# A change to a kernel

A Trainium2 kernel in Tile for eight cores. Each change is traced through the code before it is run; then its result is given, and at the end why.

## The inputs

From the reference program:

~~~python
D_MODEL = 2048
BATCH = 1
SEQ = 256
DEPTH = 1
HEAD_DIM = 128
A_HEADS = 8
DIL_PATTERNS = ((128, 1), (512, 4), (2048, 16))
B_Q_HEADS = 8
B_KV_HEADS = 2
GRID_W = 64
ROPE_THETA = 10000.0
Q_BLOCK = 128
NORM_EPS = 1e-6
PEER_HEADS = 8
PEER_N_KEYS = 128
PEER_N_EXPERTS = PEER_N_KEYS * PEER_N_KEYS
PEER_QUERY_DIM = 256
PEER_TOPK = 16
TOKEN_BLOCK = 128
A_WIDTH = A_HEADS * HEAD_DIM
B_Q_WIDTH = B_Q_HEADS * HEAD_DIM
B_KV_WIDTH = B_KV_HEADS * HEAD_DIM
MIX_WIDTH = A_WIDTH + B_Q_WIDTH
IN_COLS = 3 * A_WIDTH + B_Q_WIDTH + 2 * B_KV_WIDTH
kernel_name = "hybrid_dilated_gqa_peer_encoder"
_drawn_inputs = setup_float32
def setup_float32(seed: int = 0) -> dict:
    key = jax.random.key(0)
    ks = jax.random.split(key, 12)
    f32 = jnp.float32
    x = jax.random.normal(ks[0], (BATCH, SEQ, D_MODEL), f32)
    norm1_g = 1.0 + 0.02 * jax.random.normal(ks[1], (DEPTH, D_MODEL), f32)
    w_in = jax.random.normal(ks[2], (DEPTH, D_MODEL, IN_COLS), f32) * D_MODEL ** -0.5
    q_norm_g = 1.0 + 0.02 * jax.random.normal(ks[3], (DEPTH, HEAD_DIM), f32)
    k_norm_g = 1.0 + 0.02 * jax.random.normal(ks[4], (DEPTH, HEAD_DIM), f32)
    w_out = jax.random.normal(ks[5], (DEPTH, MIX_WIDTH, D_MODEL), f32) * MIX_WIDTH ** -0.5
    norm2_g = 1.0 + 0.02 * jax.random.normal(ks[6], (DEPTH, D_MODEL), f32)
    peer_w_query = jax.random.normal(ks[7], (DEPTH, D_MODEL, PEER_HEADS * PEER_QUERY_DIM), f32) * D_MODEL ** -0.5
    peer_sub_keys = jax.random.normal(ks[8], (DEPTH, PEER_HEADS, 2, PEER_N_KEYS, PEER_QUERY_DIM // 2), f32) * (PEER_QUERY_DIM // 2) ** -0.5
    peer_u = jax.random.normal(ks[9], (DEPTH, PEER_N_EXPERTS, D_MODEL), f32) * D_MODEL ** -0.5
    peer_v = jax.random.normal(ks[10], (DEPTH, PEER_N_EXPERTS, D_MODEL), f32) * PEER_HEADS ** -0.5
    final_norm_g = 1.0 + 0.02 * jax.random.normal(ks[11], (D_MODEL,), f32)
    return {"x": x, "norm1_g": norm1_g, "w_in": w_in, "q_norm_g": q_norm_g,
            "k_norm_g": k_norm_g, "w_out": w_out, "norm2_g": norm2_g,
            "peer_w_query": peer_w_query, "peer_sub_keys": peer_sub_keys,
            "peer_u": peer_u, "peer_v": peer_v, "final_norm_g": final_norm_g}
def setup_float32(seed=0):
    import zlib
    import numpy as np
    out = dict(_drawn_inputs(seed))
    spreads = {}
    factors = {'norm1_g': 3.409,
     'q_norm_g': 7.441,
     'k_norm_g': 8.0,
     'final_norm_g': 8.462,
     'norm2_g': 7.006}
    for name, (base, spread) in spreads.items():
        noise = np.random.default_rng([zlib.crc32(name.encode()), seed]).standard_normal(out[name].shape)
        drawn = base * np.exp(spread * noise) if base else spread * noise
        out[name] = __import__('jax').numpy.asarray(drawn.astype(out[name].dtype))
    for name, factor in factors.items():
        out[name] = (out[name] * factor).astype(out[name].dtype)
    return out
def setup_inputs():
    return {k: jnp.asarray(v).astype(jnp.bfloat16) for k, v in setup_float32(0).items()}
~~~

## The kernel

This version passes the check below.

~~~python
import math
import ml_dtypes
import numpy as np
import concourse.bass as bass
from concourse import mybir
BF = mybir.dt.bfloat16
F32 = mybir.dt.float32
I32 = mybir.dt.int32
U32 = mybir.dt.uint32
A = mybir.AluOpType
AF = mybir.ActivationFunctionType
AX = mybir.AxisListType
G = [list(range(8))]
KB = 1024
EPS = 1e-6
SC = 128 ** -0.5
def input_shard_spec():
    return {
        "peer_u": (None, ("core_a", "core_b", "hbm"), None),
        "peer_v": (None, ("core_a", "core_b", "hbm"), None),
    }
def _consts():
    i = np.arange(128)
    ident = np.eye(128)
    iota = np.tile(i[None, :], (128, 1))
    mask = (i[:, None] % 32 == i[None, :] % 32).astype(np.float32)
    sel = [(i[None, :] == 2 * i[:, None] + j - 128 * h).astype(np.float32) for h in range(2) for j in range(2)]
    cb = np.concatenate([ident, iota, mask] + sel, axis=1).astype(ml_dtypes.bfloat16)
    t = np.arange(256, dtype=np.float32)
    inv = (10000.0 ** (-np.arange(0, 64, 2, dtype=np.float32) / 64)).astype(np.float32)
    ang = np.concatenate([np.floor(t / 64)[:, None] * inv, (t % 64)[:, None] * inv], axis=-1).astype(np.float32)
    c2 = np.repeat(np.cos(ang), 2, axis=1)
    s = np.sin(ang)
    s2 = np.stack([-s, s], axis=-1).reshape(256, 128)
    rope = np.stack([c2, s2], axis=1).reshape(2, 128, 2, 128).transpose(1, 2, 0, 3)
    rope = np.ascontiguousarray(rope.reshape(128, 512), dtype=np.float32)
    d = np.abs(np.arange(256)[:, None] - np.arange(256)[None, :])
    m = (d <= 64).astype(np.float64) + ((d % 4 == 0) & (d <= 256)) + ((d % 16 == 0) & (d <= 1024))
    lm = np.where(m > 0, np.log(np.maximum(m, 1)), -1e30)
    bias = np.stack([lm - 2.0 ** -(h + 1.0) * d for h in range(8)])
    bias = bias.reshape(8, 2, 128, 256).transpose(0, 2, 1, 3).reshape(8, 128, 512).astype(np.float32)
    codes = []
    for p0_, p1_, nq in SEG:
        for p in range(p0_, p1_):
            codes += [p * 16 + q for q in range(nq)]
    codes = np.tile(np.array(codes, dtype=np.int32)[None, :], (128, 1))
    return cb, rope, np.ascontiguousarray(bias), np.ascontiguousarray(codes)
SEG = ((0, 1, 16), (1, 2, 8), (2, 4, 5), (4, 8, 3), (8, 16, 1))
MAN = {mybir.EngineType.PE, mybir.EngineType.DVE, mybir.EngineType.Activation}
NC = sum((b - a) * n for a, b, n in SEG)
def exchange(tc, out, in_, stream=None, **kw):
    with tc.collective(replica_groups=G, shared_outs=[out], sems=1, stream=stream) as cc:
        (r,) = cc.sems
        n = cc.remote_dma_broadcast_einops(out, in_, remote_sem=r, **kw)
        cc.wait_inc(r, n, acquire=[out])
def kernel(tc, ins, outs):
    nc = tc.nc
    out = outs[0]
    pid = nc.partition_id()
    cb_np, rope_np, bias_np, codes_np = _consts()
    cb_d = nc.inline_tensor(cb_np, name="c_cb")
    rope_d = nc.inline_tensor(rope_np, name="c_rope")
    bias_d = nc.inline_tensor(bias_np, name="c_bias")
    codes_d = nc.inline_tensor(codes_np, name="c_codes")
    with tc.sbuf_pool(name="big", bufs=1) as big, tc.sbuf_pool(name="sm", bufs=1) as sm, tc.psum_pool(name="ps", bufs=8) as pp:
        def ps(shape=(128, 512), dt=F32):
            return pp.tile(list(shape), dt, name="ps", tag="ps")
        def at(kb, shape, dt, name):
            return big.tile(list(shape), dt, name=name, offset=int(kb * KB))
        def st(shape, dt, name):
            return sm.tile(list(shape), dt, name=name)
        UT = [at(4 * i, [128, 8, 128, 2], BF, f"ut{i}") for i in range(16)]
        xt = [at(128 + 4 * t, [128, 2048], BF, f"x{t}") for t in range(2)]
        xhi = at(136, [128, 16, 256], BF, "xhi")
        xlo = at(144, [128, 16, 256], BF, "xlo")
        wkv = at(62, [128, 16, 64], BF, "wkv")
        wqb = at(58, [128, 16, 128], BF, "wqb")
        wka = at(54, [128, 16, 128], BF, "wka")
        wqa = at(50, [128, 16, 128], BF, "wqa")
        wva = at(46, [128, 16, 128], BF, "wva")
        rope = at(44, [128, 2, 2, 128], F32, "rope")
        gq = at(37, [128, 128], BF, "gq")
        gk = at(37.25, [128, 128], BF, "gk")
        tq = at(40, [128, 2, 2, 128], F32, "tq")
        tk = at(38, [128, 2, 2, 128], F32, "tk")
        kvs = at(37.5, [128, 2, 64], F32, "kvs")
        kvr = at(33, [128, 8, 2, 64], F32, "kvr")
        qkB = at(30, [128, 2, 2, 128], F32, "qkB")
        xs = at(29, [128, 2, 256], BF, "xs")
        bias = at(26, [128, 2, 256], F32, "bias")
        skn = at(25, [128, 2, 128], BF, "skn")
        gst = at(160, [128, 8, 16, 32], BF, "gst")
        wo = at(152, [128, 2, 8, 256], BF, "wo")
        wq = at(160, [128, 8, 2, 256], BF, "wq")
        x1t = at(168, [128, 8, 2, 256], BF, "x1t")
        cb = st([128, 7, 128], BF, "cb")
        g1n = st([16, 128], BF, "g1n")
        g2c = st([128, 2], BF, "g2c")
        def dep(x, y, sync=True):
            c = mybir.DependencyClass.Sync if sync else mybir.DependencyClass.NoSync
            tc.add_manual_dep(x.ins, y.ins.name, mybir.DependencyInfo(c, mybir.DependencyReason.DATA), reason="order")
        cbv = cb_d[:].rearrange("p (a b) -> p a b", a=7)
        nc.scalar.dma_start(out=cb[:, 0:1], in_=cbv[:, 0:1])
        nc.scalar.dma_start(out=g1n[:], in_=ins["norm1_g"][0].rearrange("(k p) -> k p", p=128))
        wi = ins["w_in"][0].rearrange("(k p) c -> p k c", p=128)
        kvc = 4096 + (pid // 4) * 128 + ((pid % 4) // 2) * 256 + (pid % 2) * 64
        for h in range(2):
            for t in range(2):
                nc.sync.dma_start(out=xt[t][:, 1024 * h:1024 * h + 1024], in_=ins["x"][0, 128 * t:128 * t + 128, 1024 * h:1024 * h + 1024])
            for k in range(2 * h, 2 * h + 2):
                nc.sync.dma_start(out=wkv[:, 4 * k:4 * k + 4], in_=wi[:, 4 * k:4 * k + 4, bass.ds(kvc, 64)])
        def load_w(w, c0):
            for h in range(4):
                nc.sync.dma_start(out=w[:, 4 * h:4 * h + 4], in_=wi[:, 4 * h:4 * h + 4, bass.ds(pid * 128 + c0, 128)])
        load_w(wqb, 3072)
        load_w(wka, 1024)
        load_w(wqa, 0)
        nc.scalar.dma_start(out=gq[:], in_=ins["q_norm_g"][0].partition_broadcast(128))
        nc.scalar.dma_start(out=gk[:], in_=ins["k_norm_g"][0].partition_broadcast(128))
        nc.scalar.dma_start(out=g2c[:], in_=ins["norm2_g"][0, bass.ds(pid * 256, 256)].rearrange("(m j) -> m j", j=2))
        nc.sync.dma_start(out=rope[:], in_=rope_d[:].rearrange("p (a b c) -> p a b c", a=2, b=2))
        load_w(wva, 2048)
        nc.sync.dma_start(out=bias[:], in_=bias_d[bass.ds(pid, 1)].rearrange("a p (b c) -> (a p) b c", b=2))
        for t in range(2):
            nc.sync.dma_start(out=xs[:, t], in_=ins["x"][0, 128 * t:128 * t + 128, bass.ds(pid * 256, 256)])
        wov = ins["w_out"][0].rearrange("(a R p) c -> p a R c", a=2, R=8)
        for a in (1, 0):
            for h in range(2):
                nc.sync.dma_start(out=wo[:, a, 4 * h:4 * h + 4], in_=wov[:, a, 4 * h:4 * h + 4, bass.ds(pid * 256, 256)])
        nc.sync.dma_start(out=skn[:], in_=ins["peer_sub_keys"][0, bass.ds(pid, 1)].rearrange("a c n d -> n (a c) d"))
        wqv = ins["peer_w_query"][0].rearrange("(R q i j) c -> R q i j c", R=8, q=8, i=16)
        for q in range(8):
            nc.sync.dma_start(out=wq[:, q], in_=wqv[:, q, :, :, bass.ds(pid * 256, 256)])
        nc.sync.dma_start(out=cb[:, 1:7], in_=cbv[:, 1:7])
        def load_u(i, gate=None):
            u = at(64 + 4 * i, [128, 4, 512], BF, f"u{i}")
            ul = ins["peer_u"][0, 128 * i:128 * i + 128].rearrange("(c el) (a f) -> el a c f", el=32, a=4)
            for a in range(4):
                d = nc.sync.dma_start(out=u[32 * a:32 * a + 32], in_=ul[:, a])
                if gate is not None:
                    dep(d, gate)
            return u
        def trans_u(i, u):
            uu = u[:].rearrange("p c f -> p (c f)").bitcast(U32).rearrange("p (c b q i) -> p q c b i", c=4, b=2, q=8)
            nc.vector.transpose(out=UT[i][:].rearrange("p q e j -> p (q e j)").bitcast(U32).rearrange("p (q c e) -> p q c e", q=8, c=4), in_=uu)
        us = [load_u(i) for i in range(3)]
        idb = cb[:, 0]
        idf = st([128, 128], F32, "idf")
        nc.vector.tensor_copy(out=idf[:], in_=idb)
        ones = st([128, 128], F32, "ones")
        nc.vector.memset(ones[:], 1.0)
        onb = st([128, 1], BF, "onb")
        nc.vector.memset(onb[:], 1.0)
        nhalf = st([128, 4], F32, "nhalf")
        nc.vector.memset(nhalf[:], -0.5)
        def rstd_of(ss, n, name, w=2):
            m = st([128, w], F32, name + "m")
            nc.gpsimd.tensor_scalar(out=m[:], in0=ss, scalar1=1.0 / n, scalar2=EPS, op0=A.mult, op1=A.add)
            r = st([128, w], F32, name)
            nc.gpsimd.tensor_tensor(out=r[:], in0=m[:], in1=nhalf[:, 0:w], op=A.pow)
            return r
        def rowcast(col, name):
            dg = at(24, [128, 2, 128], F32, name + "d") if name == "r1b" else st([128, 2, 128], F32, name + "d")
            p = ps()
            for t in range(2):
                nc.vector.tensor_scalar(out=dg[:, t], in0=idf[:], scalar1=col[:, t:t + 1], scalar2=None, op0=A.mult)
                nc.tensor.matmul(p[:, 128 * t:128 * t + 128], lhsT=ones[:], rhs=dg[:, t], start=True, stop=True)
            r = at(42, [128, 256], F32, name) if name == "r1b" else st([128, 256], F32, name)
            nc.scalar.copy(out=r[:], in_=p[:, 0:256])
            return r
        ss1 = st([128, 2], F32, "ss1")
        sqj = at(20, [128, 2048], BF, "sqj")
        g1 = st([128, 16], F32, "g1")
        dm = st([128, 4], F32, "dm")
        pkv = [ps(), ps()]
        pqb = [ps(), ps()]
        def pt_hi(p, w, n, k):
            for t in range(2):
                nc.tensor.matmul(p[t][:, 0:n], lhsT=xhi[:, k, 128 * t:128 * t + 128], rhs=w[:, k], start=k == 0, stop=False)
        def pt_lo(p, w, n, k):
            for t in range(2):
                nc.tensor.matmul(p[t][:, 0:n], lhsT=xlo[:, k, 128 * t:128 * t + 128], rhs=w[:, k], start=False, stop=k == 15)
        with tc.manual_schedule(engines=MAN):
            nc.scalar.activation(out=dm[:], in_=nhalf[:], func=AF.Exp)
            g1p = ps((128, 16), BF)
            nc.tensor.transpose(g1p[:], g1n[:], idb[0:16, 0:16])
            nc.vector.tensor_copy(out=g1[:], in_=g1p[:])
            for kk in range(8):
                p = ps((128, 2, 2, 128), BF)
                for k in range(2):
                    for t in range(2):
                        c = (2 * kk + k) * 128
                        nc.tensor.transpose(p[:, k, t], xt[t][:, c:c + 128], idb)
                for k in range(2):
                    kc = 2 * kk + k
                    nc.scalar.activation(out=xhi[:, kc], in_=p[:, k].rearrange("p t n -> p (t n)"), func=AF.Copy, scale=g1[:, kc:kc + 1])
                for k in range(2):
                    kc = 2 * kk + k
                    nc.vector.scalar_tensor_tensor(out=xlo[:, kc], in0=p[:, k].rearrange("p t n -> p (t n)"), scalar=g1[:, kc:kc + 1], in1=xhi[:, kc], op0=A.mult, op1=A.subtract)
                if kk >= 3:
                    for k in (2 * kk - 6, 2 * kk - 5):
                        pt_hi(pkv, wkv, 64, k)
            for k in range(10, 16):
                pt_hi(pkv, wkv, 64, k)
            for k in range(16):
                pt_hi(pqb, wqb, 128, k)
            for k in range(16):
                pt_lo(pkv, wkv, 64, k)
            for t in range(2):
                nc.scalar.activation(out=sqj[:], in_=xt[t][:], func=AF.Square, accum_out=ss1[:, t:t + 1])
            for t in range(2):
                nc.vector.tensor_copy(out=kvs[:, t], in_=pkv[t][:, 0:64])
            for k in range(16):
                pt_lo(pqb, wqb, 128, k)
        r1 = rstd_of(ss1[:], 2048, "r1")
        exchange(tc, kvr[:], kvs[:], stream="kv", repeat="R p a f -> S p R a f")
        for tab, g in ((tq, gq), (tk, gk)):
            nc.gpsimd.tensor_tensor(out=tab[:, 0], in0=rope[:, 0], in1=g[:].unsqueeze(1).to_broadcast([128, 2, 128]), op=A.mult)
            for e in range(2):
                nc.gpsimd.tensor_tensor(out=tab[:, 1, :, e::2], in0=rope[:, 1, :, e::2], in1=g[:, 1 - e::2].unsqueeze(1).to_broadcast([128, 2, 64]), op=A.mult)
        def hd_pass(p, w, x, first, last):
            for k in range(16):
                nc.tensor.matmul(p[:, 0:256], lhsT=w[:, k], rhs=x[:, k], start=first and k == 0, stop=last and k == 15)
        sqs = st([128, 128], BF, "sqs")
        qkT = [None, None]
        def rope_norm(i, tab):
            ropd = at(18 + i, [128, 2, 128], F32, f"ropd{i}")
            rop2 = at(16 + i, [128, 2, 128], F32, f"rop2{i}")
            ssq = st([128, 2], F32, f"ssq{i}")
            for t in range(2):
                nc.scalar.activation(out=sqs[:], in_=qkB[:, i, t], func=AF.Square, accum_out=ssq[:, t:t + 1])
            rn = rstd_of(ssq[:], 128, f"rn{i}")
            for e in range(2):
                nc.vector.tensor_tensor(out=rop2[:, :, e::2], in0=qkB[:, i, :, 1 - e::2], in1=tab[:, 1, :, e::2], op=A.mult)
            nc.vector.tensor_tensor(out=ropd[:], in0=qkB[:, i], in1=tab[:, 0], op=A.mult)
            nc.vector.tensor_tensor(out=ropd[:], in0=ropd[:], in1=rop2[:], op=A.add)
            for t in range(2):
                nc.vector.tensor_scalar(out=ropd[:, t], in0=ropd[:, t], scalar1=rn[:, t:t + 1], scalar2=SC if i == 0 else None, op0=A.mult, **({"op1": A.mult} if i == 0 else {}))
            return ropd
        def rope_tr(i, ropd):
            p = ps()
            for t in range(2):
                nc.tensor.transpose(p[:, 128 * t:128 * t + 128], ropd[:, t], idf[:])
            qt = at(22 + i, [128, 256], F32, f"bT{i}")
            nc.scalar.copy(out=qt[:], in_=p[:, 0:256])
            qkT[i] = qt
        mixr = []
        def bias_mm(s):
            for t in range(2):
                nc.tensor.matmul(s[:, 256 * t:256 * t + 256], lhsT=idf[:], rhs=bias[:, t], start=t == 0, stop=False, skip_group_check=True)
        def scores(s, qT, kT, first):
            for t in range(2):
                nc.tensor.matmul(s[:, 256 * t:256 * t + 256], lhsT=qT[:, 128 * t:128 * t + 128], rhs=kT[:], start=first, stop=True, skip_group_check=True)
        def softmax_a(a, s):
            name = "AB"[a]
            mx = st([128, 2], F32, "mx" + name)
            pe = at(47, [128, 2, 256], BF, "peA") if a == 0 else at(20, [128, 2, 256], BF, "peB")
            sm_ = st([128, 2], F32, "sm" + name)
            for t in range(2):
                sv = s[:, 256 * t:256 * t + 256]
                nc.vector.tensor_reduce(out=mx[:, t:t + 1], in_=sv, axis=AX.X, op=A.max, negate=True)
                nc.scalar.activation(out=pe[:, t], in_=sv, func=AF.Exp, bias=mx[:, t:t + 1], scale=1.0, accum_out=sm_[:, t:t + 1])
            return pe, sm_
        def softmax_b(a, pe, sm_):
            rc = st([128, 2], F32, "rc" + "AB"[a])
            for t in range(2):
                nc.vector.reciprocal(out=rc[:, t:t + 1], in_=sm_[:, t:t + 1])
                nc.vector.tensor_scalar(out=pe[:, t], in0=pe[:, t], scalar1=rc[:, t:t + 1], scalar2=None, op0=A.mult)
        def tr_p(a, pe):
            p = ps((128, 2, 256), BF)
            for t in range(2):
                for kt in range(2):
                    nc.tensor.transpose(p[:, kt, 128 * t:128 * t + 128], pe[:, t, 128 * kt:128 * kt + 128], idb)
            pT = at(48, [128, 2, 256], BF, "pTA") if a == 0 else at(21, [128, 2, 256], BF, "pTB")
            nc.vector.tensor_copy(out=pT[:], in_=p[:])
            return pT
        def attend(a, pT, v):
            name = "AB"[a]
            o = ps()
            for kt in range(2):
                nc.tensor.matmul(o[:, 0:256], lhsT=v[:, kt], rhs=pT[:, kt], start=kt == 0, stop=kt == 1)
            mo = st([128, 256], BF, "mo" + name)
            g = nc.scalar.copy(out=mo[:], in_=o[:, 0:256])
            mr = at(136 + 4 * a, [128, 8, 256], BF, "mr" + name)
            exchange(tc, mr[:], mo[:], stream="m" + name, repeat="R p t -> S p R t")
            mixr.append((a, mr))
            return g
        b4 = (pid // 4) * 4
        vb = st([128, 2, 128], BF, "vb")
        kaT = at(28, [128, 256], F32, "kaT")
        qaT = at(32, [128, 256], F32, "qaT")
        va = st([128, 2, 128], BF, "va")
        with tc.manual_schedule(engines=MAN):
            for t in range(2):
                nc.vector.tensor_scalar(out=qkB[:, 0, t], in0=pqb[t][:, 0:128], scalar1=r1[:, t:t + 1], scalar2=None, op0=A.mult)
            r1b = rowcast(r1, "r1b")
            rdq = rope_norm(0, tq)
            pka = ps()
            hd_pass(pka, wka, xhi, True, False)
            hd_pass(pka, wka, xlo, False, True)
            rope_tr(0, rdq)
            nc.vector.scalar_tensor_tensor(out=kaT[:], in0=pka[:, 0:256], scalar=SC, in1=r1b[:], op0=A.mult, op1=A.mult)
            pqa = ps()
            hd_pass(pqa, wqa, xhi, True, False)
            for t in range(2):
                nc.vector.tensor_scalar(out=qkB[:, 1, t].rearrange("p (s f) -> p s f", s=2), in0=kvr[:, bass.ds(b4, 2), t], scalar1=r1[:, t:t + 1], scalar2=None, op0=A.mult)
            rdk = rope_norm(1, tk)
            for t in range(2):
                nc.gpsimd.tensor_scalar(out=vb[:, t].rearrange("p (s f) -> p s f", s=2), in0=kvr[:, bass.ds(b4 + 2, 2), t], scalar1=r1[:, t:t + 1], scalar2=None, op0=A.mult)
            hd_pass(pqa, wqa, xlo, False, True)
            sA = ps()
            bias_mm(sA)
            rope_tr(1, rdk)
            nc.vector.tensor_tensor(out=qaT[:], in0=pqa[:, 0:256], in1=r1b[:], op=A.mult)
            pva = [ps(), ps()]
            for k in range(16):
                nc.tensor.matmul(pva[0][:, 0:128], lhsT=xhi[:, k, 0:128], rhs=wva[:, k], start=k == 0, stop=k == 15)
            scores(sA, qaT, kaT, False)
            sB = ps()
            scores(sB, qkT[0], qkT[1], True)
            nc.scalar.activation(out=va[:, 0], in_=pva[0][:, 0:128], func=AF.Copy, scale=r1[:, 0:1])
            eA = softmax_a(0, sA)
            for k in range(16):
                nc.tensor.matmul(pva[1][:, 0:128], lhsT=xhi[:, k, 128:256], rhs=wva[:, k], start=k == 0, stop=k == 15)
            softmax_b(0, *eA)
            eB = softmax_a(1, sB)
            nc.scalar.activation(out=va[:, 1], in_=pva[1][:, 0:128], func=AF.Copy, scale=r1[:, 1:2])
            pTA = tr_p(0, eA[0])
            gate1 = attend(0, pTA, va)
            softmax_b(1, *eB)
            pTB = tr_p(1, eB[0])
            attend(1, pTB, vb)
        us += [load_u(i, gate1) for i in range(3, 5)]
        g2f = st([128, 2], F32, "g2f")
        nc.gpsimd.tensor_copy(out=g2f[:], in_=g2c[:])
        iotai = st([128, 128], I32, "iotai")
        nc.gpsimd.iota(iotai[:], pattern=[[1, 128]], base=0, channel_multiplier=0)
        msk = st([128, 3], I32, "msk")
        for c, v in enumerate((-128, -256, 127)):
            nc.gpsimd.iota(msk[:, c:c + 1], pattern=[[0, 1]], base=v, channel_multiplier=0)
        m15 = st([128, 2], I32, "m15")
        for c, v in enumerate((240, 15)):
            nc.gpsimd.iota(m15[:, c:c + 1], pattern=[[0, 1]], base=v, channel_multiplier=0)
        io16 = st([128, 2, 16], F32, "io16")
        for c, v in enumerate((16, 1)):
            nc.gpsimd.iota(io16[:, c], pattern=[[v, 16]], base=0, channel_multiplier=0, allow_small_or_imprecise_dtypes=True)
        codes = st([128, NC], I32, "codes")
        nc.sync.dma_start(out=codes[:], in_=codes_d[:])
        fgb = at(176, [128, 512], BF, "fgb")
        x1g = st([128, 2, 256], BF, "x1g")
        x1b = st([128, 2, 256], BF, "x1b")
        x1q = at(46, [128, 2, 256], BF, "x1q")
        hT = at(144, [128, 16, 256], BF, "hT")
        ohA = at(128, [128, 32, 128], BF, "ohA")
        ohB = at(152, [128, 32, 128], BF, "ohB")
        gr_ = at(136, [128, 8, 16, 32], BF, "grr")
        V = [None] * 16
        def trans(i):
            trans_u(i, us[i])
        x1s = at(177, [128, 8, 2, 256], BF, "x1s")
        NRAW = 4
        def mm(i, p, q0, q1):
            xx = x1t if i < NRAW else x1s
            for q in range(q0, q1):
                for j in range(2):
                    nc.tensor.matmul(p[:, 0:256], lhsT=UT[i][:, q, :, j], rhs=xx[:, q, j], start=(q == 0 and j == 0), stop=(q == 7 and j == 1))
        def evac(i, p, r2b):
            if i < NRAW:
                a = sm.tile([128, 256], F32, name="act", bufs=2)
                nc.vector.tensor_tensor(out=a[:], in0=p[:, 0:256], in1=r2b[:], op=A.mult)
                nc.scalar.activation(out=hT[:, i], in_=a[:], func=AF.Gelu_apprx_tanh)
            else:
                nc.scalar.activation(out=hT[:, i], in_=p[:, 0:256], func=AF.Gelu_apprx_tanh)
        def chunk(i, r2b):
            p = ps()
            mm(i, p, 0, 8)
            evac(i, p, r2b)
        with tc.manual_schedule(engines=MAN):
            px = [ps(), ps()]
            wos = wo[:].rearrange("p a R (m j) -> p a R j m", j=2)
            xsv = xs[:].rearrange("p t (m j) -> p t j m", j=2)
            for j in range(2):
                for t in range(2):
                    nc.tensor.matmul(px[j][:, 128 * t:128 * t + 128], lhsT=xsv[:, t, j], rhs=idb, start=t == 0, stop=False, skip_group_check=True)
            skp = ps((128, 2, 128), BF)
            skT = st([128, 2, 128], BF, "skT")
            for c in range(2):
                nc.tensor.transpose(skp[:, c], skn[:, c], idb)
            nc.scalar.copy(out=skT[:], in_=skp[:])
            for a, mr in mixr:
                for j in range(2):
                    for R in range(8):
                        nc.tensor.matmul(px[j][:, 0:256], lhsT=wos[:, a, R, j], rhs=mr[:, R], start=False, stop=(a == 1 and R == 7), skip_group_check=True)
            for i in range(3):
                trans(i)
            nc.vector.tensor_scalar(out=x1g[:, 0], in0=px[0][:, 0:256], scalar1=g2f[:, 0:1], scalar2=None, op0=A.mult)
            gate = nc.scalar.activation(out=x1g[:, 1], in_=px[1][:, 0:256], func=AF.Copy, scale=g2f[:, 1:2])
            exchange(tc, x1t[:], x1g[:], stream="x1", repeat="R (x i) j t -> S (R i) x j t", sizes=dict(i=16))
            for j in range(2):
                nc.scalar.activation(out=x1q[:, j], in_=px[j][:, 0:256], func=AF.Square)
            p = ps()
            for t in range(2):
                for j in range(2):
                    nc.tensor.matmul(p[:, t:t + 1], lhsT=x1q[:, j, 128 * t:128 * t + 128], rhs=onb[:], start=j == 0, stop=j == 1)
            ss2p = st([128, 2], F32, "ss2p")
            nc.scalar.copy(out=ss2p[:], in_=p[:, 0:2])
            ss2r = st([128, 8, 2], F32, "ss2r")
            exchange(tc, ss2r[:], ss2p[:], stream="ss", repeat="R p t -> S p R t")
            for j in range(2):
                nc.vector.tensor_copy(out=x1b[:, j], in_=px[j][:, 0:256])
            x1r = st([128, 8, 2, 32], BF, "x1r")
            exchange(tc, x1r[:], x1b[:], stream="xr", rearrange="R m j (S t) -> S m R j t")
            us += [load_u(i, gate) for i in range(5, 16)]
            for i in range(3, 5):
                trans(i)
            ss2 = st([128, 2], F32, "ss2")
            nc.vector.tensor_reduce(out=ss2[:], in_=ss2r[:].rearrange("p R t -> p t R"), axis=AX.X, op=A.add)
            r2 = rstd_of(ss2[:], 2048, "r2")
            x1c = st([128, 2, 2, 4, 32], BF, "x1c")
            for g in range(2):
                nc.gpsimd.tensor_copy(out=x1c[:, g], in_=x1r[:, g::2].rearrange("p c j t -> p j c t"))
            qTb = at(133, [128, 2, 256], BF, "qTb")
            def query(c):
                p = ps()
                for q in range(8):
                    for j in range(2):
                        nc.tensor.matmul(p[:, 0:256], lhsT=wq[:, q, j, 128 * c:128 * c + 128], rhs=x1t[:, q, j], start=(q == 0 and j == 0), stop=(q == 7 and j == 1))
                nc.scalar.copy(out=qTb[:, c], in_=p[:, 0:256])
            query(0)
            trans(5)
            r2b = rowcast(r2, "r2b")
            for q in range(6):
                nc.gpsimd.tensor_tensor(out=x1s[:, q], in0=x1t[:, q], in1=r2b[:].unsqueeze(1).to_broadcast([128, 2, 256]), op=A.mult)
            query(1)
            trans(6)
            trans(7)
            for q in range(6, 8):
                nc.vector.tensor_tensor(out=x1s[:, q], in0=x1t[:, q], in1=r2b[:].unsqueeze(1).to_broadcast([128, 2, 256]), op=A.mult)
            pc = [ps() for _ in range(4)]
            mm(0, pc[0], 0, 4)
            p = ps()
            for t in range(2):
                for c in range(2):
                    nc.tensor.matmul(p[:, 256 * t + 128 * c:256 * t + 128 * c + 128], lhsT=qTb[:, c, 128 * t:128 * t + 128], rhs=skT[:, c], start=True, stop=True)
            mm(0, pc[0], 4, 8)
            sc = at(128, [128, 2, 2, 128], F32, "sc")
            for t in range(2):
                nc.vector.tensor_scalar(out=sc[:, t].rearrange("p c n -> p (c n)"), in0=p[:, 256 * t:256 * t + 256], scalar1=r2[:, t:t + 1], scalar2=None, op0=A.mult)
            for i in range(1, 4):
                mm(i, pc[i], 0, 8)
            sci = sc[:].bitcast(I32).rearrange("p t c n -> p (t c) n")
            nc.vector.tensor_tensor(out=sci, in0=sci, in1=msk[:, 0:1].unsqueeze(2).to_broadcast([128, 4, 128]), op=A.bitwise_and)
            nc.vector.tensor_tensor(out=sci, in0=sci, in1=iotai[:].unsqueeze(1).to_broadcast([128, 4, 128]), op=A.bitwise_or)
            top = st([128, 2, 2, 16], F32, "top")
            scr = st([128, 4, 128], F32, "scr")
            tc4 = [(t, c) for t in range(2) for c in range(2)]
            for t, c in tc4:
                nc.vector.max(out=top[:, t, c, 0:8], in_=sc[:, t, c])
            evac(0, pc[0], r2b)
            for t, c in tc4:
                nc.vector.match_replace(out=scr[:, 2 * t + c], in_to_replace=top[:, t, c, 0:8], in_values=sc[:, t, c], imm_value=-3e38)
            for t, c in tc4:
                nc.vector.max(out=top[:, t, c, 8:16], in_=scr[:, 2 * t + c])
            evac(1, pc[1], r2b)
            idxi = st([128, 2, 2, 16], I32, "idxi")
            idx = st([128, 2, 2, 16], F32, "idx")
            cand = st([128, 2, NC], F32, "cand")
            o = 0
            for a0, a1, nq in SEG:
                na = a1 - a0
                nc.vector.tensor_tensor(
                    out=cand[:, :, o:o + na * nq].rearrange("p t (a b) -> p t a b", a=na),
                    in0=top[:, :, 0, a0:a1].unsqueeze(3).to_broadcast([128, 2, na, nq]),
                    in1=top[:, :, 1, 0:nq].unsqueeze(2).to_broadcast([128, 2, na, nq]), op=A.add)
                o += na * nq
            ci = cand[:].bitcast(I32)
            nc.vector.tensor_tensor(out=ci, in0=ci, in1=msk[:, 1:2].unsqueeze(2).to_broadcast([128, 2, NC]), op=A.bitwise_and)
            nc.vector.tensor_tensor(out=ci, in0=ci, in1=codes[:].unsqueeze(1).to_broadcast([128, 2, NC]), op=A.bitwise_or)
            evac(2, pc[2], r2b)
            best = st([128, 2, 16], F32, "best")
            for t in range(2):
                nc.vector.max(out=best[:, t, 0:8], in_=cand[:, t])
            nbm = st([128, 2], F32, "nbm")
            nc.vector.tensor_scalar(out=nbm[:], in0=best[:, :, 0], scalar1=-1.0, scalar2=None, op0=A.mult)
            for t in range(2):
                nc.vector.match_replace(out=scr[:, t, 0:NC], in_to_replace=best[:, t, 0:8], in_values=cand[:, t], imm_value=-3e38)
            for t in range(2):
                nc.vector.max(out=best[:, t, 8:16], in_=scr[:, t, 0:NC])
            nc.vector.tensor_tensor(out=idxi[:].rearrange("p t c n -> p (t c n)"), in0=top[:].bitcast(I32).rearrange("p t c n -> p (t c n)"), in1=msk[:, 2:3].to_broadcast([128, 64]), op=A.bitwise_and)
            nc.vector.tensor_copy(out=idx[:], in_=idxi[:])
            gz = st([128, 2], F32, "gz")
            ge = st([128, 2, 16], F32, "ge")
            nc.scalar.activation(out=gz[:, 0:1], in_=nhalf[:, 0:1], func=AF.Exp)
            for t in range(2):
                nc.scalar.activation(out=ge[:, t], in_=best[:, t], func=AF.Exp, bias=nbm[:, t:t + 1], scale=1.0, accum_out=gz[:, t:t + 1])
            for i in range(4, 6):
                chunk(i, r2b)
            pqi = st([128, 2, 2, 16], I32, "pqi")
            pqf = st([128, 2, 2, 16], F32, "pqf")
            for c in range(2):
                nc.vector.tensor_tensor(out=pqi[:, c], in0=best[:].bitcast(I32), in1=m15[:, c:c + 1].unsqueeze(2).to_broadcast([128, 2, 16]), op=A.bitwise_and)
            nc.vector.tensor_copy(out=pqf[:], in_=pqi[:])
            L = st([128, 2, 48], F32, "L")
            eq = at(130, [128, 2, 2, 16, 16], F32, "eq")
            for t, c in tc4:
                nc.vector.tensor_tensor(out=eq[:, c, t], in0=pqf[:, c, t].unsqueeze(2).to_broadcast([128, 16, 16]), in1=io16[:, c].unsqueeze(1).to_broadcast([128, 16, 16]), op=A.is_equal)
            evac(3, pc[3], r2b)
            for t, c in tc4:
                nc.vector.tensor_tensor(out=eq[:, c, t], in0=eq[:, c, t], in1=idx[:, t, c].unsqueeze(1).to_broadcast([128, 16, 16]), op=A.mult)
            gr = st([128, 2], F32, "gr")
            nc.vector.reciprocal(out=gr[:], in_=gz[:])
            for t in range(2):
                nc.vector.tensor_scalar(out=L[:, t, 32:48], in0=ge[:, t], scalar1=gr[:, t:t + 1], scalar2=None, op0=A.mult)
            for c in range(2):
                nc.vector.tensor_reduce(out=L[:, :, 16 * c:16 * c + 16], in_=eq[:, c], axis=AX.X, op=A.add)
            p6 = ps()
            mm(6, p6, 0, 4)
            p = ps()
            for t in range(2):
                nc.tensor.transpose(p[0:48, 128 * t:128 * t + 128], L[:, t], idf[:])
            LT = at(134, [48, 256], F32, "LT")
            gate2 = nc.scalar.copy(out=LT[:], in_=p[0:48, 0:256])
            mm(6, p6, 4, 8)
            evac(6, p6, r2b)
            Lr = st([128, 3, 32], F32, "Lr")
            exchange(tc, Lr[:], LT[:], stream="L", rearrange="R (a j) (S t) -> S (R j) a t", sizes=dict(a=3))
            trans(8)
            trans(9)
            chunk(7, r2b)
            for i in range(16):
                V[i] = at(64 + 4 * i, [128, 2048], BF, f"v{i}")
            def load_v(i, h, g):
                d = nc.sync.dma_start(out=V[i][:, 1024 * h:1024 * h + 1024], in_=ins["peer_v"][0, 128 * i:128 * i + 128, 1024 * h:1024 * h + 1024])
                dep(d, g)
            nLr = st([128, 32], F32, "nLr")
            nc.gpsimd.tensor_scalar(out=nLr[:], in0=Lr[:, 1], scalar1=-1.0, scalar2=None, op0=A.mult)
            for b in range(8):
                for k, t in enumerate(range(4 * b, 4 * b + 4)):
                    nc.vector.tensor_scalar(out=ohA[:, t], in0=cb[:, 1], scalar1=Lr[:, 0, t:t + 1], scalar2=Lr[:, 2, t:t + 1], op0=A.is_equal, op1=A.mult)
                    if k == 0:
                        ab = sm.tile([128, 128], BF, name="ab", bufs=2)
                        nc.scalar.activation(out=ab[:], in_=cb[:, 1], func=AF.Abs, bias=nLr[:, t:t + 1])
                        nc.scalar.activation(out=ohB[:, t], in_=ab[:], func=AF.Relu, bias=1.0, scale=-1.0)
                    else:
                        e = nc.vector if k == 2 else nc.gpsimd
                        e.tensor_scalar(out=ohB[:, t], in0=cb[:, 1], scalar1=Lr[:, 1, t:t + 1], scalar2=None, op0=A.is_equal)
                if b % 2 == 1:
                    trans(9 + b // 2 + 1)
                    chunk(8 + b // 2, r2b)
                p = ps((128, 4, 128))
                for t in range(4):
                    nc.tensor.matmul(p[:, t], lhsT=ohB[:, 4 * b + t], rhs=ohA[:, 4 * b + t], start=True, stop=True)
                gate3 = nc.scalar.copy(out=gst[:].rearrange("p s i t -> p t s i")[:, 4 * b:4 * b + 4], in_=p[:].rearrange("p t (s i) -> p t s i", s=8))
            for i in range(14, 16):
                trans(i)
            for i in range(12, 16):
                chunk(i, r2b)
            for i in range(16):
                load_v(i, 0, gate2)
            for ch in range(4):
                nc.sync.dma_start(out=fgb[32 * ch:32 * ch + 32], in_=ins["final_norm_g"][512 * ch:512 * ch + 512].partition_broadcast(32))
            for i in range(16):
                load_v(i, 1, gate3)
            exchange(tc, gr_[:], gst[:], stream="G", rearrange="R p S i t -> S p R i t")
            for i in range(16):
                hv = hT[:, i].rearrange("p (R t) -> p R t", R=8)
                nc.vector.tensor_tensor(out=hv, in0=hv, in1=gr_[:, :, i], op=A.mult)
            part = [at(0 + 2 * g, [128, 8, 4, 32], BF, f"part{g}") for g in range(4)]
            pr = [at(8 + 2 * g, [128, 8, 4, 32], BF, f"pr{g}") for g in range(4)]
            y = ps()
            def vmm(g, ch):
                d0 = 128 * (g + 4 * ch)
                p = ps()
                for i in range(16):
                    nc.tensor.matmul(p[:, 0:256], lhsT=V[i][:, d0:d0 + 128], rhs=hT[:, i], start=i == 0, stop=i == 15)
                e = nc.scalar.copy if ch % 2 else nc.vector.tensor_copy
                e(out=part[g][:, :, ch], in_=p[:, 0:256].rearrange("p (s t) -> p s t", s=8))
            def ysum(g):
                yo = y[:, 128 * g:128 * g + 128]
                for j in range(2):
                    nc.tensor.matmul(yo, lhsT=x1c[:, g // 2, j].rearrange("p c t -> p (c t)"), rhs=cb[:, 3 + 2 * (g % 2) + j], start=j == 0, stop=False)
                for R in range(8):
                    nc.tensor.matmul(yo, lhsT=pr[g][:, R].rearrange("p c t -> p (c t)"), rhs=idb, start=False, stop=R == 7)
            for g in range(4):
                for ch in range(2):
                    vmm(g, ch)
            mkf = at(22, [128, 128], F32, "mkf")
            nc.vector.tensor_copy(out=mkf[:], in_=cb[:, 2])
            for g in range(4):
                for ch in range(2, 4):
                    vmm(g, ch)
                exchange(tc, pr[g][:], part[g][:], stream=f"p{g % 2}", rearrange="R p S c t -> S p R c t")
                if g > 0:
                    ysum(g - 1)
            ysum(3)
            ysq = at(20, [128, 512], F32, "ysq")
            yss = st([128, 1], F32, "yss")
            nc.scalar.activation(out=ysq[:], in_=y[:], func=AF.Square, accum_out=yss[:])
            p = ps()
            nc.tensor.matmul(p[:, 0:1], lhsT=mkf[:], rhs=yss[:], start=True, stop=True)
            yt = st([128, 1], F32, "yt")
            nc.vector.tensor_copy(out=yt[:], in_=p[:, 0:1])
            r3 = rstd_of(yt[:], 2048, "r3", w=1)
            yo = st([128, 512], BF, "yo")
            nc.vector.scalar_tensor_tensor(out=yo[:], in0=y[:], scalar=r3[:, 0:1], in1=fgb[:], op0=A.mult, op1=A.mult)
        yr = at(24, [128, 8, 512], BF, "yr")
        exchange(tc, yr[:], yo[:], stream="y", repeat="R p f -> S p R f")
        ov = out[0].rearrange("(R t) (c f) -> c t R f", R=8, c=4)
        for ch in range(4):
            (nc.sync if ch % 2 else nc.scalar).dma_start(out=ov[ch], in_=yr[32 * ch:32 * ch + 32])
~~~

## The check

Each version is built for the chip and then run in the instruction-level simulator with its race detector on. The run must end, and the outputs must be finite and agree with the reference within bounds. A version can fail by a data race, a semaphore race, a deadlock, NaN or inf, wrong values, a read of memory that it has not written, or a refusal by the build. The simulator fills memory that was never written with NaN and refuses most reads of bytes that still belong to an earlier tile. Tile gives a tile its slot at its first write; tiles of one tag take their slots in the order in which the code first writes them, while other ready work may be reordered; a deadlock over slots is found when the kernel is built. The race detector takes semaphore waits and drains, with what follows from them, as order. Queue order serves between TensorE's matmuls and transposes, except in the row-tile case below; on another engine it does not order a compute instruction's write after an earlier compute instruction's read, whatever the distance. It also counts as data races, when nothing orders them, two engines on one PSUM bank and 32-partition quadrant, reads included; two matmuls from different row tiles of one tiling mode into one bank and quadrant; and two Pool instructions in which different Q7 cores both read or both write the same 16 partitions, the cores being counted from each operand's start partition. A wait on an engine's compute instruction covers its earlier compute instructions. Most reads of SBUF or PSUM bytes last written under another tensor's name are refused, padding included.

## Change 1, to the kernel above

~~~diff
--- before.py
+++ after.py
@@ -146,13 +146,25 @@
         us = [load_u(i) for i in range(3)]
         idb = cb[:, 0]
         idf = st([128, 128], F32, "idf")
-        nc.vector.tensor_copy(out=idf[:], in_=idb)
         ones = st([128, 128], F32, "ones")
-        nc.vector.memset(ones[:], 1.0)
         onb = st([128, 1], BF, "onb")
-        nc.vector.memset(onb[:], 1.0)
         nhalf = st([128, 4], F32, "nhalf")
-        nc.vector.memset(nhalf[:], -0.5)
+        wz = at(48, [128, 512], BF, "wz")
+        with tc.manual_schedule(engines=MAN):
+            nc.vector.memset(nhalf[:], -0.5)
+            nc.vector.memset(wz[:], 0.0)
+            nc.vector.memset(ones[:], 1.0)
+            nc.vector.memset(onb[:], 1.0)
+            nc.vector.tensor_copy(out=idf[:], in_=idb)
+        wzs = st([128, 128], BF, "wzs")
+        nc.gpsimd.memset(wzs[:], 0.0)
+        def warm(n, src=None):
+            p = ps()
+            for _ in range(n):
+                if src is None:
+                    nc.tensor.matmul(p[:], lhsT=wz[:, 0:128], rhs=wz[:], start=True, stop=True)
+                else:
+                    nc.tensor.matmul(p[:, 0:256], lhsT=wzs[:], rhs=src, start=True, stop=True)
         def rstd_of(ss, n, name, w=2):
             m = st([128, w], F32, name + "m")
             nc.gpsimd.tensor_scalar(out=m[:], in0=ss, scalar1=1.0 / n, scalar2=EPS, op0=A.mult, op1=A.add)
@@ -172,16 +184,18 @@
         sqj = at(20, [128, 2048], BF, "sqj")
         g1 = st([128, 16], F32, "g1")
         dm = st([128, 4], F32, "dm")
-        pkv = [ps(), ps()]
-        pqb = [ps(), ps()]
+        pkvb, pqbb = ps(), ps()
+        pkv = [pkvb[:, 0:64], pkvb[:, 64:128]]
+        pqb = [pqbb[:, 0:128], pqbb[:, 128:256]]
         def pt_hi(p, w, n, k):
             for t in range(2):
-                nc.tensor.matmul(p[t][:, 0:n], lhsT=xhi[:, k, 128 * t:128 * t + 128], rhs=w[:, k], start=k == 0, stop=False)
+                nc.tensor.matmul(p[t], lhsT=xhi[:, k, 128 * t:128 * t + 128], rhs=w[:, k], start=k == 0 and t == 0, stop=False, skip_group_check=True)
         def pt_lo(p, w, n, k):
             for t in range(2):
-                nc.tensor.matmul(p[t][:, 0:n], lhsT=xlo[:, k, 128 * t:128 * t + 128], rhs=w[:, k], start=False, stop=k == 15)
+                nc.tensor.matmul(p[t], lhsT=xlo[:, k, 128 * t:128 * t + 128], rhs=w[:, k], start=False, stop=k == 15, skip_group_check=True)
         with tc.manual_schedule(engines=MAN):
             nc.scalar.activation(out=dm[:], in_=nhalf[:], func=AF.Exp)
+            warm(7)
             g1p = ps((128, 16), BF)
             nc.tensor.transpose(g1p[:], g1n[:], idb[0:16, 0:16])
             nc.vector.tensor_copy(out=g1[:], in_=g1p[:])
@@ -209,7 +223,7 @@
             for t in range(2):
                 nc.scalar.activation(out=sqj[:], in_=xt[t][:], func=AF.Square, accum_out=ss1[:, t:t + 1])
             for t in range(2):
-                nc.vector.tensor_copy(out=kvs[:, t], in_=pkv[t][:, 0:64])
+                nc.vector.tensor_copy(out=kvs[:, t], in_=pkv[t])
             for k in range(16):
                 pt_lo(pqb, wqb, 128, k)
         r1 = rstd_of(ss1[:], 2048, "r1")
@@ -245,6 +259,7 @@
             nc.scalar.copy(out=qt[:], in_=p[:, 0:256])
             qkT[i] = qt
         mixr = []
+        mo_src = []
         def bias_mm(s):
             for t in range(2):
                 nc.tensor.matmul(s[:, 256 * t:256 * t + 256], lhsT=idf[:], rhs=bias[:, t], start=t == 0, stop=False, skip_group_check=True)
@@ -254,7 +269,7 @@
         def softmax_a(a, s):
             name = "AB"[a]
             mx = st([128, 2], F32, "mx" + name)
-            pe = at(47, [128, 2, 256], BF, "peA") if a == 0 else at(20, [128, 2, 256], BF, "peB")
+            pe = at(58, [128, 2, 256], BF, "peA") if a == 0 else at(20, [128, 2, 256], BF, "peB")
             sm_ = st([128, 2], F32, "sm" + name)
             for t in range(2):
                 sv = s[:, 256 * t:256 * t + 256]
@@ -271,7 +286,7 @@
             for t in range(2):
                 for kt in range(2):
                     nc.tensor.transpose(p[:, kt, 128 * t:128 * t + 128], pe[:, t, 128 * kt:128 * kt + 128], idb)
-            pT = at(48, [128, 2, 256], BF, "pTA") if a == 0 else at(21, [128, 2, 256], BF, "pTB")
+            pT = at(59, [128, 2, 256], BF, "pTA") if a == 0 else at(21, [128, 2, 256], BF, "pTB")
             nc.vector.tensor_copy(out=pT[:], in_=p[:])
             return pT
         def attend(a, pT, v):
@@ -281,6 +296,7 @@
                 nc.tensor.matmul(o[:, 0:256], lhsT=v[:, kt], rhs=pT[:, kt], start=kt == 0, stop=kt == 1)
             mo = st([128, 256], BF, "mo" + name)
             g = nc.scalar.copy(out=mo[:], in_=o[:, 0:256])
+            mo_src.append(mo[:])
             mr = at(136 + 4 * a, [128, 8, 256], BF, "mr" + name)
             exchange(tc, mr[:], mo[:], stream="m" + name, repeat="R p t -> S p R t")
             mixr.append((a, mr))
@@ -292,11 +308,11 @@
         va = st([128, 2, 128], BF, "va")
         with tc.manual_schedule(engines=MAN):
             for t in range(2):
-                nc.vector.tensor_scalar(out=qkB[:, 0, t], in0=pqb[t][:, 0:128], scalar1=r1[:, t:t + 1], scalar2=None, op0=A.mult)
-            r1b = rowcast(r1, "r1b")
+                nc.vector.tensor_scalar(out=qkB[:, 0, t], in0=pqb[t], scalar1=r1[:, t:t + 1], scalar2=None, op0=A.mult)
             rdq = rope_norm(0, tq)
             pka = ps()
             hd_pass(pka, wka, xhi, True, False)
+            r1b = rowcast(r1, "r1b")
             hd_pass(pka, wka, xlo, False, True)
             rope_tr(0, rdq)
             nc.vector.scalar_tensor_tensor(out=kaT[:], in0=pka[:, 0:256], scalar=SC, in1=r1b[:], op0=A.mult, op1=A.mult)
@@ -326,10 +342,10 @@
             eB = softmax_a(1, sB)
             nc.scalar.activation(out=va[:, 1], in_=pva[1][:, 0:128], func=AF.Copy, scale=r1[:, 1:2])
             pTA = tr_p(0, eA[0])
-            gate1 = attend(0, pTA, va)
+            attend(0, pTA, va)
             softmax_b(1, *eB)
             pTB = tr_p(1, eB[0])
-            attend(1, pTB, vb)
+            gate1 = attend(1, pTB, vb)
         us += [load_u(i, gate1) for i in range(3, 5)]
         g2f = st([128, 2], F32, "g2f")
         nc.gpsimd.tensor_copy(out=g2f[:], in_=g2c[:])
@@ -349,7 +365,7 @@
         fgb = at(176, [128, 512], BF, "fgb")
         x1g = st([128, 2, 256], BF, "x1g")
         x1b = st([128, 2, 256], BF, "x1b")
-        x1q = at(46, [128, 2, 256], BF, "x1q")
+        x1q = at(60, [128, 2, 256], BF, "x1q")
         hT = at(144, [128, 16, 256], BF, "hT")
         ohA = at(128, [128, 32, 128], BF, "ohA")
         ohB = at(152, [128, 32, 128], BF, "ohB")
@@ -387,7 +403,10 @@
             for c in range(2):
                 nc.tensor.transpose(skp[:, c], skn[:, c], idb)
             nc.scalar.copy(out=skT[:], in_=skp[:])
+            warm(4, mo_src[0])
             for a, mr in mixr:
+                if a == 1:
+                    warm(4, mo_src[0])
                 for j in range(2):
                     for R in range(8):
                         nc.tensor.matmul(px[j][:, 0:256], lhsT=wos[:, a, R, j], rhs=mr[:, R], start=False, stop=(a == 1 and R == 7), skip_group_check=True)
@@ -426,6 +445,7 @@
                     for j in range(2):
                         nc.tensor.matmul(p[:, 0:256], lhsT=wq[:, q, j, 128 * c:128 * c + 128], rhs=x1t[:, q, j], start=(q == 0 and j == 0), stop=(q == 7 and j == 1))
                 nc.scalar.copy(out=qTb[:, c], in_=p[:, 0:256])
+            warm(14, x1g[:, 0])
             query(0)
             trans(5)
             r2b = rowcast(r2, "r2b")
~~~

### Trace

1. The diff, in order.
 - The constants go into a manual block in the order nhalf, wz, ones, onb, idf. New tiles are `wz` (big, 48 KiB) and `wzs` (sm, 256 bytes), and `warm` is a new helper on PSUM tag "ps".
 - pkv and pqb shrink from two banks each to column halves of one bank each, with new start flags.
 - `warm(7)` goes before g1p, and the kvs and qkB reads use the new slices.
 - peA moves 47→58, pTA 48→59 and x1q 46→60.
 - rowcast r1b moves behind the first pka pass.
 - gate1 now comes from attend(1).
 - Later warms of 4, 4 and 14 matmuls read moA and x1g.

2. Legality of the warm operands. `wz[:, 0:128]` is a 128×128 bf16 lhsT and `wz[:]` is 512 columns, so the output is 128×512 fp32, exactly one 2 KiB bank. The later form uses wzs 128×128 with 256 columns of moA or of `x1g[:, 0]`. `nc.gpsimd.memset(wzs[:], 0.0)` writes SBUF only. Every operand is written under its own name before its first read: wz on DVE, moA by `nc.scalar.copy(out=mo[:]...`, x1g[:, 0] by the DVE tensor_scalar. The warm banks are never read, and successive matmuls into one bank are TensorE queue order with a single row tile.

3. Do the shared banks keep their accumulation? At kk=3, k=0, t=0 the matmul has start=True and clears the bank's bits on all four quadrants (M=128), writing columns 0:64. Then t=1 has start=False: columns 64:128 have clear bits, so it overwrites. For k=1 through 15 both halves add, then the xlo pass adds with start=False throughout. The PSUM rules of the Trainium skill describe exactly this idiom: `first_mm` only on the first matmul in the bank × quadrant, with groups on disjoint columns. pqbb is the same with columns 0:128 and 128:256. The two kvs copies follow all of pt_lo(pkv), so DVE does not meet a PE write in that bank; pqb's writes are in another bank.

4. Slots of tag "ps". pkvb and pqbb are two tiles where there were four, and their first writes come at kk=3 and later. Each warm tile is dropped after its last matmul, since nothing else touches it. Around mixr the live tiles are px ×2, skp and one warm tile, and around `warm(14, ...)` the px pair, the ss2 tile and the warm tile. Eight are never all held.

5. wz covers 48–49 KiB (512 × 2 bytes). wva at 46 is 16 × 128 × 2 = 4 KiB, so it covers 46–50. `load_w(wva, 2048)` is written earlier in the code than `nc.vector.memset(wz[:], 0.0)`, and wva is read much later by pva. Does this destroy wva, or lock?
 - The passing kernel shows how overlapping offsets behave. peA at 47 lay inside wva, and `eA = softmax_a(0, sA)` stood before the pva[1] matmuls that still read wva. It gave right values, so a tile's bytes are held until its readers finish and the other tile's first write waits.
 - Case wva first: the wz memset would wait for the pva matmuls, while PE holds warm(7) in front of them. That is a cycle, and the build would report it.
 - Case wz first: the wva load waits for seven matmuls that need nothing but wz.
 - Which first write comes first? wz and wva have different tags, so code order does not bind them. Sync must issue x (4), wkv (4), wqb, wka and wqa (12) and rope (1), 21 transfers, before wva. DVE has only the 4-column nhalf memset in front of wz, with no input to wait for. The skill puts dispatch at about 50 ns per DMA, so wva's turn is near 1 µs, while DVE reaches wz in a small part of that.
 - The slot goes at the first write, so wz takes 48–49 and wva follows its release. The scheduler's actual tick order is not printed, so this remains the uncertain place.

6. Does the late wva load create another cycle? It waits on PE only; warm(7) is PE's first work and wz is DVE's second. Sync may hold bias, xs, wo and the u loads behind it for the seven cold 512-column matmuls, about 3 µs. Neither warm(7) nor any wz write depends on them. The first wva read comes after pqa.

7. Constant order. `nc.scalar.activation(out=dm[:], in_=nhalf[:]...` reads nhalf, which is now first. The idf copy waits on the first cb load, issued on the scalar queue before everything else. ones, onb and idf are read later, by rowcast and the ss2 matmuls.

8. The moved tiles. peA takes 58–59, pTA 59–60 and x1q 60–61, all in wqb's 58–62. wqb's last reader is `pt_lo(pqb, wqb, 128, k)`, which PE runs before attention. wka ends at 58 and wkv starts at 62. UT[14] (56–60) and UT[15] (60–64) are written by the last transposes, after peA, pTA and x1q are finished.

9. rowcast. DVE now does rope_norm(0) before dg, and PE does pka's xhi pass before the ones matmuls. dg needs only r1 and idf; rope_norm needs qkB, tq and Pool's rn. None of these waits on the PE work after rowcast. r1b at 42–43 is written before its first reader, the kaT instruction. The pass of xlo continues pka in a different bank from rowcast's.

10. gate1 now waits for attend(1)'s copy, which needs the kv exchange and sB. u3 and u4 feed only `trans(3)` and `trans(4)`, which come after. Attention needs no DMA placed behind those loads.

11. Later warms. mixr holds a=0 then a=1; px's open groups are in other banks, so the warm starts do not clear them. moA and x1g are read while an exchange reads them too, and neither is rewritten. The sources are finite and the results are discarded.

12. Space. big ends at 177 + 8 = 185 KiB = 189440 bytes. Added at 32-byte padding, sm comes to about 22592 bytes; wzs makes 22848. The total is 212288 against about 212,800, leaving about 500 bytes.

13. No race or wrong sum was found. The riskiest access is the wz memset over wva's range; if wva took its slot first, a deadlock at build would come before anything else. The line that closes it is `nc.vector.memset(wz[:], 0.0)` second on DVE, against a wva load 21 transfers deep on sync. The forecast is a pass, with deadlock as the chief alternative.

Verdict before the run: it passes the check (chance of passing: 66 in 100).

### Result

The version deadlocked.

~~~text
concourse.bass_interp.DeadlockException: Deadlock detected!
Tile wz_219 (needed by I-223, InstMemset from kernel.py::155) is waiting for a slot of tag 'offset=49152 bytes=1024 bufs=1 align_bytes=32' of pool 'big' (bufs=1); live tiles on the bytes of that tag's free slots: wva_134.
If tiles on the same bytes must be live at the same time, give one of them other bytes, for example with offset= or a larger ring window.
Core 0, ins I-224, InstMemset from kernel.py::156 deadlocked waiting for instruction I-223, InstMemset from kernel.py::155 to start in instruction I-224
Core 0, ins I-225, InstMemset from kernel.py::157 deadlocked waiting for instruction I-224, InstMemset from kernel.py::156 to start in instruction I-225
Core 0, ins I-226, InstTensorCopy from kernel.py::158 deadlocked waiting for instruction I-225, InstMemset from kernel.py::157 to start in instruction I-226
Core 0, ins I-240, InstMatmult from kernel.py::165 deadlocked waiting for instruction I-223, InstMemset from kernel.py::155 to complete in instruction I-240
Core 0, ins I-241, InstMatmult from kernel.py::165 deadlocked waiting for instruction I-223, InstMemset from kernel.py::155 to complete in instruction I-241
Core 0, ins I-241, InstMatmult from kernel.py::165 deadlocked waiting for instruction I-240, InstMatmult from kernel.py::165 to start in instruction I-241
Core 0, ins I-242, InstMatmult from kernel.py::165 deadlocked waiting for instruction I-241, InstMatmult from kernel.py::165 to start in instruction I-242
Core 0, ins I-243, InstMatmult from kernel.py::165 deadlocked waiting for instruction I-242, InstMatmult from kernels/tile
~~~

## Trying a fix

Step 5's wva-first case is the fault: wz_219 at offset 49152, 48 KiB, waits in I-223 for wva_134, while I-240, from warm(7), waits for I-223 ahead of wva's readers. Overlapping tiles keep program order, and the wva load stands first. wz needs bytes unused until later; 0 KiB suits it.

~~~diff
--- before.py
+++ after.py
@@ -150,5 +150,5 @@
         onb = st([128, 1], BF, "onb")
         nhalf = st([128, 4], F32, "nhalf")
-        wz = at(48, [128, 512], BF, "wz")
+        wz = at(0, [128, 512], BF, "wz")
         with tc.manual_schedule(engines=MAN):
             nc.vector.memset(nhalf[:], -0.5)
~~~

Bytes 0 to 1 KiB have no earlier tile, so the memset starts at once. Their next tile is UT[0], first written by trans(0) much later, after warm(7) has run; part[0] follows. The big pool still ends at 185 KiB and the total stays 212288 of about 212,800 bytes. The shared pkv and pqb banks, the moved peA, pTA and x1q and the later warms remain untested, so a hidden second fault is the main risk. Chance of passing: 88 in 100.

The patched version passed the check.

The pass confirms that `wz` at 0 KiB clears the cycle and that no second fault fails this check; the patched version was not run on a chip. The patch cures the fault and gives up no part of the change. `UT[0]` now waits for `warm(7)`, long finished by then. Writing the `wz` memset ahead of `load_w(wva, 2048)` would be another place to mend, but it was not run. No hunk was tested alone.

## Why change 1 failed

Of tiles placed by offset that overlap, Tile keeps the first writes in program order, and each waits for the last use of the earlier tile on its bytes; this is how Tile works, whichever engine is free first. Before the change `peA` and `pTA` also lay over `wva`, but no `wva` reader waited for either of them, so their waits could end.

On a chip. The build stops while the instructions are being ordered, so no program exists and nothing reaches a chip.

The trace in hindsight. Step 5 went wrong. It wrote out the exact cycle under "Case wva first", then dismissed it: "wva's turn is near 1 µs, while DVE reaches wz in a small part of that". Its premise "wz and wva have different tags, so code order does not bind them" is false for tiles placed by offset on the same bytes. The estimate over 21 transfers therefore decided nothing.

The same step read the passing kernel rightly: the first write of `peA` waits for the `pva[1]` matmuls.

Step 6 checked only the case of `wz` first, and step 13 repeated the timing argument as the closing line. Step 2's check that each operand is written before its first read was sound but could not show the wait.

To carry over. When an added early tile shares bytes with a tile whose load is written earlier, the load has the bytes first, so check whether any use of the older tile waits for the new tile, directly or by standing behind the new tile's reader on an ordered engine. An estimate of DMA issue time does not rule that cycle out.
